# A change to a kernel

A Trainium2 kernel in Tile for eight cores. Each change is traced through the code before it is run; then its result is given, and at the end why.

## The inputs

From the reference program:

~~~python
D_MODEL = 1024
BATCH = 1
SEQ = 1024
DEPTH = 1
N_MIXERS = 2
N_FNET_LAYERS = (DEPTH + N_MIXERS - 1) // N_MIXERS
N_SSD_LAYERS = DEPTH // N_MIXERS
LN_EPS = 1e-5
DEEPNORM_ALPHA = (2.0 * DEPTH) ** 0.25
DEEPNORM_BETA = (8.0 * DEPTH) ** -0.25
FN_WIDTH = D_MODEL
FN_GROUPS = 8
FN_GROUP_DIM = FN_WIDTH // FN_GROUPS
SSM_EXPAND = 2
D_INNER = SSM_EXPAND * D_MODEL
HEAD_DIM = 64
N_SSM_HEADS = D_INNER // HEAD_DIM
SSM_GROUPS = 8
HEADS_PER_GROUP = N_SSM_HEADS // SSM_GROUPS
D_STATE = 128
SSM_CONV = 5
CHUNK = 128
CONV_DIM = D_INNER + 2 * SSM_GROUPS * D_STATE
D_IN_PROJ = D_INNER + CONV_DIM + 2 * N_SSM_HEADS
D_FF = 2816
FF_CONV = 3
kernel_name = "bidir_fnet_ssd_hybrid_deepnorm"
~~~

The reference program's inputs, by name, type and shape, before any split over the cores:

~~~text
x: bfloat16 [1, 1024, 1024]
emb_ln_g: bfloat16 [1024]
emb_ln_b: bfloat16 [1024]
fn_w_in: bfloat16 [1, 1024, 1024]
fn_b_in: bfloat16 [1, 1024]
fn_w_out: bfloat16 [1, 1024, 1024]
fn_b_out: bfloat16 [1, 1024]
ssd_w_in: bfloat16 [0, 1024, 6208]
ssd_conv_w: bfloat16 [0, 5, 4096]
ssd_conv_b: bfloat16 [0, 4096]
ssd_a_log_fwd: bfloat16 [0, 32]
ssd_a_log_bwd: bfloat16 [0, 32]
ssd_dt_bias_fwd: bfloat16 [0, 32]
ssd_dt_bias_bwd: bfloat16 [0, 32]
ssd_d: bfloat16 [0, 32]
ssd_norm_g: bfloat16 [0, 2048]
ssd_w_out: bfloat16 [0, 2048, 1024]
ln_tok_g: bfloat16 [1, 1024]
ln_tok_b: bfloat16 [1, 1024]
ff_w_up: bfloat16 [1, 1024, 5632]
ff_conv_w: bfloat16 [1, 3, 5632]
ff_conv_b: bfloat16 [1, 5632]
ff_w_down: bfloat16 [1, 2816, 1024]
ln_ffn_g: bfloat16 [1, 1024]
ln_ffn_b: bfloat16 [1, 1024]
~~~

## The kernel

This version passes the check below. Lines that stand in the diff are not repeated here, as marked.

~~~python
# ... lines 1 to 4 stand in the diff
from concourse import mybir
from concourse.libnrt import PhysicalAddress, get_dma_mask_from_physical, logical_to_physical_core_id
BF = mybir.dt.bfloat16
F32 = mybir.dt.float32
ALU = mybir.AluOpType
ACTF = mybir.ActivationFunctionType
ENG = mybir.EngineType
G = [list(range(8))]
ALPHA = 2.0 ** 0.25
EPS = 1e-5
N = 1024
NS = 129
FS = 352
KP = [128, 128, 96]
def input_shard_spec():
    return {}
def _tables():
    rows = np.zeros((8, 128), np.int64)
    for t in range(8):
        rows[t, 0:64] = 64 * t + np.arange(64)
        rows[t, 64:128] = 961 - 64 * t + np.arange(64)
    rows[0, 127] = 512
    n = rows.reshape(-1)
    tab = np.zeros((8, N, NS), np.float64)
    rs = np.zeros((8, NS), np.float64)
    for c in range(8):
        k = 64 * c + np.arange(64)
        ph = 2 * np.pi * ((n[:, None] * k[None, :]) % N) / N
        tab[c, :, 0:64] = np.cos(ph)
        tab[c, :, 65:129] = np.sin(ph)
    tab[0, :, 64] = np.where(n % 2 == 0, 1.0, -1.0) - 1.0
    rs[0, 0] = N
    rs[0, 64] = -N
    tab /= 32.0
    rs /= 32.0
    t = tab.reshape(8, 8, 128, NS).transpose(0, 2, 1, 3).reshape(8, 128, 8 * NS)
    r = np.broadcast_to(rs[:, None, :], (8, 128, NS))
    t = np.concatenate([t, r], axis=2).reshape(8 * 128, 9 * NS)
    c = np.arange(128)
# ... lines 44 to 50 stand in the diff
    sel[:, 3, 128:256] = 1.0
    sel[:, 4, 256:384] = 1.0
    sel[:, 5, 384:512] = ALPHA
    sel[:, 6, 512:640] = 1.0
    sel[:, 7, 640:768] = 1.0
    sel[:, 2, 768:] = rs
    bf = ml_dtypes.bfloat16
    return t.astype(bf), ct.astype(bf), pm, sel.reshape(64, -1).astype(bf)
def kernel(tc, ins, outs):
    nc = tc.nc
    V, S, P, T, SY = nc.vector, nc.scalar, nc.gpsimd, nc.tensor, nc.sync
    x = ins["x"][0]
    w_in = ins["fn_w_in"][0]
    w_out = ins["fn_w_out"][0]
    w_up = ins["ff_w_up"][0]
    w_dn = ins["ff_w_down"][0]
    cw = ins["ff_conv_w"][0]
    cb = ins["ff_conv_b"][0]
    out = outs[0][0]
    t_np, ct_np, pm_np, sel_np = _tables()
    seq_tab = nc.inline_tensor(t_np, name="seq_tab")
    ch_tab = nc.inline_tensor(ct_np, name="ch_tab")
    pm_tab = nc.inline_tensor(pm_np, name="pm_tab")
    sel_tab = nc.inline_tensor(sel_np, name="sel_tab")
    def dep(a, b, why):
        tc.add_manual_dep(a.ins, b.ins.name,
                          mybir.DependencyInfo(mybir.DependencyClass.Sync, mybir.DependencyReason.DATA), reason=why)
    with (
        tc.sbuf_pool(name="sb", bufs=1) as sb,
# ... lines 80 to 89 stand in the diff
        xh = sb.tile([128, 8, 1024], BF, name="xh")
        rows8 = sb.tile([8, 1024], BF, name="rows8")
        cwt = sb.tile([4, 2, FS], BF, name="cwt")
# ... lines 93 to 99 stand in the diff
        hA = [sb.tile([128, 8, 2, 64], BF, name=f"hA{i}") for i in range(4)]
        hB = [sb.tile([128, 8, 4, 64], BF, name=f"hB{i}") for i in range(2)]
        gsend = [[sb.tile([KP[p], 8, 64], BF, name=f"gs{h}{p}") for p in range(3)] for h in range(2)]
        grecv = [[sb.tile([KP[p], 8, 64], BF, name=f"gr{h}{p}") for p in range(3)] for h in range(2)]
# ... lines 104 to 111 stand in the diff
            SY.dma_start(out=xt[0:64, 2 * m:2 * m + 2, :],
                         in_=x[128 * m:128 * m + 128, :].rearrange("(a p) d -> p a d", p=64))
            if m == 0:
                SY.dma_start(out=xt[64:128, 1, :], in_=x[897:961, :])
                SY.dma_start(out=xt[64:127, 0, :], in_=x[961:1024, :])
                SY.dma_start(out=xt[127:128, 0, :], in_=x[512:513, :])
            else:
                b = 961 - 64 * (2 * m + 1)
                SY.dma_start(out=xt[64:128, 2 * m:2 * m + 2, :][:, ::-1, :],
                             in_=x[b:b + 128, :].rearrange("(a p) d -> p a d", p=64))
        load_pair(1)
        pida = S.partition_id()
# ... lines 124 to 140 stand in the diff
            P.dma_start(out=rows8[i:i + 1, :], in_=src.rearrange("(a b) -> a b", a=1))
        for k in range(8):
            SY.dma_start(out=wi[:, k, :], in_=w_in[k * 128:(k + 1) * 128, :])
        pid = SY.partition_id()
        for h in range(2):
            for q in range(4):
                SY.dma_start(out=wo[:, h, 2 * q:2 * q + 2, :],
# ... lines 148 to 158 stand in the diff
            for gv in range(2):
                V.memset(hpA[p][gv][:, 0:1], 0.0)
        for p in range(2):
            for gv in range(2):
                V.memset(hpB[p][gv][:, 513:514], 0.0)
                V.memset(yb[p][gv][:, 512:513], 0.0)
        ident = ctab[:, 3, :]
        def rstd_of(r, ve):
            P.tensor_tensor(r, ve, mhalf[:], ALU.pow)
        sc = sb.tile([128, 8, 8], F32, name="sc")
        scw = sb.tile([128, 6, 4], F32, name="scw")
        YT = sb.tile([128, 8, NS], BF, name="YT")
        HT = sb.tile([128, 9, NS], BF, name="HT")
        fT = sb.tile([128, 8, 128], BF, name="fT")
        r1 = sb.tile([128, 1024], BF, name="r1")
        xoh = sb.tile([128, 1024], BF, name="xoh")
        g0bc = sb.tile([128, 1024], BF, name="g0bc")
# ... lines 176 to 181 stand in the diff
        so6 = st.tile([128, 2, 6], F32, name="s6")
        for i in range(2):
            V.bn_stats(so6[:, i, :], xo[:, i * 512:(i + 1) * 512])
        mvo = st.tile([128, 2], F32, name="mv")
        V.bn_aggr(mvo[:], so6[:].rearrange("p a b -> p (a b)"))
        veo = st.tile([128, 1], F32, name="ve")
        V.tensor_scalar(veo[:], mvo[:, 1:2], EPS, None, ALU.add)
# ... lines 189 to 231 stand in the diff
                    S.activation(xh[:, s, :], xt[:, s, :], ACTF.Identity, scale=stall[:, s, 1:2],
                                 bias=stall[:, s, 2:3])
                elif s == 1:
                    S.activation(xh[:, s, 0:512], xt[:, s, 0:512], ACTF.Identity, scale=stall[:, s, 1:2],
                                 bias=stall[:, s, 2:3])
                    V.tensor_scalar(xh[:, s, 512:1024], xt[:, s, 512:1024], stall[:, s, 0:1], stall[:, s, 1:2],
                                    ALU.subtract, ALU.mult)
                else:
                    V.tensor_scalar(xh[:, s, :], xt[:, s, :], stall[:, s, 0:1], stall[:, s, 1:2],
                                    ALU.subtract, ALU.mult)
# ... lines 242 to 261 stand in the diff
            for k in range(8):
# ... lines 263 to 302 stand in the diff
            V.tensor_scalar(ve[:], mv[:, 1:2], EPS, None, ALU.add)
            rs_ = st.tile([128, 1], F32, name="rstd")
# ... lines 305 to 317 stand in the diff
                if k % 2:
# ... lines 319 to 334 stand in the diff
                                                     repeat="R p a f -> S p R a f", local_sem=loc)
                ag.append(cc.last_trigger)
                cc.wait_inc(cc.sems[i], inc, acquire=[hA[i][:]])
            for i in range(2):
                inc = cc.remote_dma_broadcast_einops(hB[i][:], hown[:, 1, 4 * i:4 * i + 4, :],
                                                     remote_sem=cc.sems[4 + i], repeat="R p a f -> S p R a f",
# ... lines 341 to 354 stand in the diff
                ups[h, p] = [pu.tile([128, 512], F32, name=f"up{gv}") for gv in range(2)]
                for k in range(8):
                    rhs = hA[k // 2][:, :, k % 2, :] if h == 0 else hB[k // 4][:, ::-1, k % 4, :]
                    for gv in range(2):
                        T.matmul(ups[h, p][gv][:K, :], wu[:, k, gv, p * 128:p * 128 + K], rhs,
                                 start=(k == 0), stop=(k == 7))
            def evac(h, p):
# ... lines 362 to 374 stand in the diff
                    for k in range(8):
                        T.matmul(ups[0, p][gv][:K, 0:1], wu[:, k, gv, p * 128:p * 128 + K],
                                 hB[k // 4][:, 0, k % 4, 63:64], start=(k == 0), stop=(k == 7), skip_group_check=True)
                    V.tensor_copy(hpA[p][gv][:K, 513:514], ups[0, p][gv][:K, 0:1])
            def glu(h, p):
                K = KP[p]
                for gv in range(2):
# ... lines 382 to 388 stand in the diff
                                           ALU.mult, ALU.add)
                ys = yb[p % 2]
                sg = wk.tile([128, 513], BF, name="sg")
                S.activation(sg[:K, :], ys[0][:K, :], ACTF.Silu)
                gs = gsend[h][p]
                if h == 0:
                    V.tensor_tensor(gs[:].rearrange("p a b -> p (a b)"), sg[:K, 0:512], ys[1][:K, 0:512], ALU.mult)
                else:
                    V.tensor_tensor(gs[:, ::-1, :], sg[:K, 1:513].rearrange("p (a b) -> p a b", b=64),
                                    ys[1][:K, 1:513].rearrange("p (a b) -> p a b", b=64), ALU.mult)
                    V.tensor_tensor(gs[:, 0, 63:64], sg[:K, 0:1], ys[1][:K, 0:1], ALU.mult)
                sem = cc.sems[6 + h * 3 + p]
# ... lines 401 to 434 stand in the diff
                V.scalar_tensor_tensor(ve[:], ms[:, 1:2], EPS, m2[:], ALU.add, ALU.subtract)
# ... lines 436 to 508 stand in the diff
~~~

## The check

Each version is built for the chip and then run in the instruction-level simulator with its race detector on. The run must end, and the outputs must be finite and agree with the reference within bounds. A version can fail by a data race, a semaphore race, a deadlock, NaN or inf, wrong values, a read of memory that it has not written, or a refusal by the build. The simulator fills memory that was never written with NaN and refuses most reads of bytes that still belong to an earlier tile. Tile gives a tile its slot at its first write; tiles of one tag take their slots in the order in which the code first writes them, while other ready work may be reordered; a deadlock over slots is found when the kernel is built.

## Change 1, to the kernel above

~~~diff
--- before.py
+++ after.py
@@ -1,4 +1,5 @@
 import math
+from contextlib import ExitStack
 import numpy as np
 import ml_dtypes
 import concourse.bass as bass
@@ -44,7 +45,8 @@
     ph = 2 * np.pi * ((c[:, None] * c[None, :]) % 128) / 128
     s = 1 / math.sqrt(128.0)
     ct = np.concatenate([np.cos(ph) * s, np.sin(ph) * s, -np.sin(ph) * s, np.eye(128)], axis=1)
-    pm = (0.5 * (c[:, None] % 64 == c[None, :] % 64)).astype(np.float32)
+    pm = np.concatenate([0.5 * (c[:, None] % 64 == c[None, :] % 64), 0.25 * (c[:, None] % 32 == c[None, :] % 32)],
+                        axis=1).astype(np.float32)
     sel = np.zeros((8, 8, 6 * 128 + NS), np.float64)
     sel[:, 0, 0:128] = 1.0
     sel[:, 1, 128:256] = ALPHA
@@ -80,10 +82,11 @@
         tc.sbuf_pool(name="wk", bufs=2) as wk,
         tc.sbuf_pool(name="st", bufs=4) as st,
         tc.manual_schedule(),
+        ExitStack() as es,
     ):
         tab = sb.tile([128, 9, NS], BF, name="tab")
         ctab = sb.tile([128, 4, 128], BF, name="ctab")
-        pmt = sb.tile([128, 128], F32, name="pmt")
+        pmt = sb.tile([128, 2, 128], F32, name="pmt")
         sel = sb.tile([8, 6 * 128 + NS], BF, name="sel")
         xo = sb.tile([128, 1024], BF, name="xo")
         xt = sb.tile([128, 8, 1024], BF, name="xt")
@@ -93,7 +96,7 @@
         wi = sb.tile([128, 8, 1024], BF, name="wi")
         wo = sb.tile([128, 2, 8, 512], BF, name="wo")
         wu = sb.tile([128, 8, 2, FS], BF, name="wu")
-        wd = [sb.tile([128, 8, 1024], BF, name=f"wd{p}") for p in range(2)] + [xh]
+        wd = [xt, sb.tile([128, 8, 1024], BF, name="wd1"), xh]
         dm = sb.tile([128, 512], BF, name="dm")
         mhalf = sb.tile([128, 1], F32, name="mhalf")
         hown = sb.tile([128, 2, 8, 64], BF, name="hown")
@@ -104,8 +107,8 @@
         hpA = [[sb.tile([128, 514], BF, name=f"hpA{p}{gv}") for gv in range(2)] for p in range(3)]
         hpB = [[sb.tile([128, 514], BF, name=f"hpB{p}{gv}") for gv in range(2)] for p in range(2)]
         yb = [[sb.tile([128, 513], BF, name=f"y{p}{gv}") for gv in range(2)] for p in range(2)]
-        oall = [xt[:, 0:4, :].rearrange("p a (b c) -> p (a b) c", b=2),
-                xt[:, 4:8, :].rearrange("p a (b c) -> p (a b) c", b=2)]
+        oA = sb.tile([128, 8, 512], BF, name="oA")
+        oB = [sb.tile([128, 8, 256], BF, name=f"oB{i}") for i in range(2)]
         so = sb.tile([128, 3], F32, name="so")
         stall = sb.tile([128, 8, 3], F32, name="stall")
         def load_pair(m):
@@ -124,17 +127,16 @@
         S.dma_start(out=xo[0:64, :], in_=x[bass.ds(pida * 64, 64), :])
         S.dma_start(out=xo[64:127, :], in_=x[bass.ds(961 - pida * 64, 63), :])
         S.dma_start(out=xo[127:128, :], in_=x[bass.ds(1024 - ((pida + 7) % 8 + 1) * 64, 1), :])
+        S.preload_act_table_set("silu_and_others")
         S.dma_start(out=tab[:], in_=seq_tab[bass.ds(pida * 128, 128), :].rearrange("p (a b) -> p a b", b=NS))
         S.dma_start(out=sel[:], in_=sel_tab[bass.ds(pida * 8, 8), :])
         S.dma_start(out=cwt[0:3, :, :],
                     in_=cw.rearrange("t (g f) -> t g f", g=2)[:, :, bass.ds(pida * FS, FS)])
         S.dma_start(out=cwt[3:4, :, :],
                     in_=cb.rearrange("(a g f) -> a g f", a=1, g=2)[:, :, bass.ds(pida * FS, FS)])
-        S.preload_act_table_set("silu_and_others")
+        SY.dma_start(out=ctab[:], in_=ch_tab[:, :].rearrange("p (a b) -> p a b", b=128))
         for m in (2, 3, 0):
             load_pair(m)
-            if m == 2:
-                SY.dma_start(out=ctab[:], in_=ch_tab[:, :].rearrange("p (a b) -> p a b", b=128))
         for i, nm in enumerate(["emb_ln_g", "emb_ln_b", "fn_b_in", "fn_b_out", "ln_tok_g", "ln_tok_b",
                                 "ln_ffn_g", "ln_ffn_b"]):
             src = ins[nm][:] if i < 2 else ins[nm][0]
@@ -148,11 +150,9 @@
                              in_=w_out[q * 256:(q + 1) * 256, h * 512:(h + 1) * 512]
                              .rearrange("(k p) f -> p k f", p=128))
         wup = w_up.rearrange("(k p) (g f) -> p k g f", p=128, g=2)
-        def load_wu(p):
-            return [SY.dma_start(out=wu[:, :, gv, p * 128:p * 128 + KP[p]],
-                                 in_=wup[:, :, gv, bass.ds(pid * FS + p * 128, KP[p])]) for gv in range(2)]
-        load_wu(0)
-        load_wu(1)
+        for k in range(8):
+            SY.dma_start(out=wu[:, k, :, :], in_=wup[:, k, :, bass.ds(pid * FS, FS)])
+        SY.dma_start(out=pmt[:], in_=pm_tab[:, :].rearrange("p (a b) -> p a b", a=2))
         V.memset(dm[:], 0.25)
         V.memset(mhalf[:], -0.5)
         for p in range(3):
@@ -176,6 +176,9 @@
         g1bc = sb.tile([128, 1024], BF, name="g1bc")
         g2h = sb.tile([128, 512], BF, name="g2h")
         b2h = sb.tile([128, 512], BF, name="b2h")
+        g2q = sb.tile([128, 256], BF, name="g2q")
+        b2q = sb.tile([128, 256], BF, name="b2q")
+        ab1 = sb.tile([128, 1024], BF, name="ab1")
         xh1 = sb.tile([128, 1024], BF, name="xh1")
         r2 = sb.tile([128, 1024], BF, name="r2")
         rsf = sb.tile([128, NS], F32, name="rsf")
@@ -189,43 +192,57 @@
         V.tensor_copy(so[:, 0:1], mvo[:, 0:1])
         nmu = st.tile([128, 1], F32, name="nmu")
         V.tensor_scalar(nmu[:], mvo[:, 0:1], -1.0, None, ALU.mult)
-        rstd_of(so[:, 1:2], veo[:])
-        P.tensor_tensor(so[:, 2:3], so[:, 1:2], nmu[:], ALU.mult)
         with tc.collective(replica_groups=G, shared_outs=[stall[:]], sems=1) as cc:
+            rstd_of(so[:, 1:2], veo[:])
+            P.tensor_tensor(so[:, 2:3], so[:, 1:2], nmu[:], ALU.mult)
             inc = cc.remote_dma_broadcast_einops(stall[:], so[:], remote_sem=cc.sems[0], repeat="R p f -> S p R f")
             cc.wait_inc(cc.sems[0], inc, acquire=[stall[:]])
+        shared = [t[:] for t in hA + hB + grecv[0] + grecv[1] + [oA] + oB]
+        cc = es.enter_context(tc.collective(replica_groups=G, shared_outs=shared, sems=16))
         with tc.psum_pool(name="pa", bufs=1) as pa:
+            def bank(tag, dt=F32):
+                return pa.tile([128, 512 if dt is F32 else 1024], dt, name="b" + tag, tag=tag)
             def warm(dst, n, rhs=None):
                 for _ in range(n):
                     T.matmul(dst, dm[:, 0:128], dm[:] if rhs is None else rhs, start=True, stop=True,
                              skip_group_check=True)
-            zw = pa.tile([128, 2, 512], F32, name="zw", tag="Z")
-            Yp = pa.tile([128, 3, 512], F32, name="Yp", tag="Y")
-            psm = pa.tile([128, 3, 1024], BF, name="psm", tag="H")
+            zw = bank("Z0")
+            Yp = [bank(f"Y{i}") for i in range(3)]
+            psm = bank("H0", BF)
             def yslot(t, j):
-                return t[:, j // 3, (j % 3) * NS:(j % 3 + 1) * NS]
-            def bcast(parts):
-                z = pa.tile([128, 2, 512], F32, name="zb", tag="Z")
+                return t[j // 3][:, (j % 3) * NS:(j % 3 + 1) * NS]
+            def bview(t, n=3):
+                return t[:, 0:n * NS].rearrange("p (a c) -> p a c", c=NS)
+            def bcast(h, parts):
+                z = bank(f"Z{h}")
                 for (o, l, r) in parts:
                     T.matmul(o(z), l, r, start=True, stop=True, skip_group_check=True)
                 return z
-            warm(zw[:, 0, :], 4, xt[:, 4, 0:512])
+            def brow(dst, c0, h):
+                z = bcast(h, [(lambda z: z[:], sel[:, c0:c0 + 128], rows8[:, h * 512:(h + 1) * 512])])
+                S.copy(dst[:, h * 512:(h + 1) * 512], z[:])
+            def bsplit(dst, c0, h, m):
+                w = 1024 * m // 128
+                z = bcast(h, [(lambda z, q=q: z[q * m:q * m + m, 0:w], sel[:, c0:c0 + m],
+                               rows8[:, q * w:(q + 1) * w]) for q in range(128 // m)])
+                S.copy(dst[:], z[:, 0:w])
+            warm(zw[:], 12)
             for k in range(8):
-                T.transpose(psm[:, 0, k * 8:k * 8 + 8], rows8[:, k * 128:(k + 1) * 128], ident[0:8, 0:8])
+                T.transpose(psm[:, k * 8:k * 8 + 8], rows8[:, k * 128:(k + 1) * 128], ident[0:8, 0:8])
             for gv in range(2):
                 for p in range(3):
                     j = gv * 3 + p
-                    T.transpose(psm[:KP[p], 0, 64 + j * 4:68 + j * 4], cwt[:, gv, p * 128:p * 128 + KP[p]],
+                    T.transpose(psm[:KP[p], 64 + j * 4:68 + j * 4], cwt[:, gv, p * 128:p * 128 + KP[p]],
                                 ident[0:4, 0:4])
-            warm(zw[:, 0, :], 7, xt[:, 7, 0:512])
-            z = bcast([(lambda z, h=h: z[:, h, :], sel[:, 0:128], rows8[:, h * 512:(h + 1) * 512])
-                       for h in range(2)])
+            brow(g0bc, 0, 0)
+            brow(g0bc, 0, 1)
+            warm(bank("Z0")[:], 10)
             V.tensor_copy(rsf[:], tab[:, 8, :])
-            V.tensor_copy(sc[:].rearrange("p a b -> p (a b)"), psm[:, 0, 0:64])
-            V.tensor_copy(scw[:, 0:2].rearrange("p a b -> p (a b)"), psm[:, 0, 64:72])
-            V.tensor_copy(scw[:, 3:5].rearrange("p a b -> p (a b)"), psm[:, 0, 76:84])
-            V.tensor_copy(scw[:96, 2, :], psm[:96, 0, 72:76])
-            V.tensor_copy(scw[:96, 5, :], psm[:96, 0, 84:88])
+            V.tensor_copy(sc[:].rearrange("p a b -> p (a b)"), psm[:, 0:64])
+            V.tensor_copy(scw[:, 0:2].rearrange("p a b -> p (a b)"), psm[:, 64:72])
+            V.tensor_copy(scw[:, 3:5].rearrange("p a b -> p (a b)"), psm[:, 76:84])
+            V.tensor_copy(scw[:96, 2, :], psm[:96, 72:76])
+            V.tensor_copy(scw[:96, 5, :], psm[:96, 84:88])
             order = [2, 3, 4, 5, 6, 7, 0, 1]
             for i, s in enumerate(order):
                 if s in (4, 7):
@@ -242,20 +259,23 @@
                 for d in range(8):
                     T.matmul(yslot(Yp, d), xh[:, s, d * 128:(d + 1) * 128], tab[:, s, :],
                              start=(i == 0 and d % 3 == 0), stop=(i == 7), skip_group_check=True)
-            for b, nt in ((0, 3), (2, 2)):
-                V.tensor_tensor(YT[:, 3 * b:3 * b + nt, :], Yp[:, b, 0:nt * NS].rearrange("p (a c) -> p a c", c=NS),
+            def yevac(b, nt):
+                V.tensor_tensor(YT[:, 3 * b:3 * b + nt, :], bview(Yp[b], nt),
                                 sc[:, 3 * b:3 * b + nt, 0:1].to_broadcast([128, nt, NS]), ALU.mult)
-            for d in (3, 4, 5):
-                S.activation(YT[:, d, :], yslot(Yp, d), ACTF.Copy, scale=sc[:, d, 0:1])
-            for sl in (slice(0, 3), slice(3, 6), slice(6, 8)):
+            def yfix(sl):
                 for col in (0, 64):
                     V.scalar_tensor_tensor(YT[:, sl, col], sc[:, sl, 1], rsf[:, col:col + 1], YT[:, sl, col],
                                            ALU.mult, ALU.add)
-            S.copy(g0bc[:, 0:512], z[:, 0, :])
-            S.copy(g0bc[:, 512:1024], z[:, 1, :])
+            for d in (3, 4, 5):
+                S.activation(YT[:, d, :], yslot(Yp, d), ACTF.Copy, scale=sc[:, d, 0:1])
+            yevac(0, 3)
+            yfix(slice(0, 3))
+            yfix(slice(3, 6))
+            yevac(2, 2)
+            yfix(slice(6, 8))
             V.tensor_scalar(xoh[:], xo[:], so[:, 0:1], so[:, 1:2], ALU.subtract, ALU.mult)
             V.scalar_tensor_tensor(r1[:], xoh[:], ALPHA, g0bc[:], ALU.mult, ALU.mult)
-            Hp = pa.tile([128, 3, 512], F32, name="Hp", tag="H")
+            Hp = [bank(f"H{i}") for i in range(3)]
             for c in range(8):
                 T.matmul(yslot(Hp, c), rows8[:, c * 128:(c + 1) * 128], sel[:, 768:768 + NS],
                          start=(c % 3 == 0), stop=False, skip_group_check=True)
@@ -263,40 +283,46 @@
                 for c in range(8):
                     T.matmul(yslot(Hp, c), wi[:, k, c * 128:(c + 1) * 128], YT[:, k, :],
                              start=False, stop=(k == 7), skip_group_check=True)
-                if k == 2:
-                    z = bcast([(lambda z, h=h: z[:, h, :], sel[:, 256:384], rows8[:, h * 512:(h + 1) * 512])
-                               for h in range(2)])
-                    S.copy(g1bc[:, 0:512], z[:, 0, :])
-                    S.copy(g1bc[:, 512:1024], z[:, 1, :])
-                if k == 4:
-                    z = bcast([(lambda z, h=h, j=j: z[h * 64:h * 64 + 64, j, :],
-                                sel[:, 512 + j * 128:512 + j * 128 + 64], rows8[:, h * 512:(h + 1) * 512])
-                               for j in range(2) for h in range(2)])
-                    S.copy(g2h[:], z[:, 0, :])
-                    S.copy(b2h[:], z[:, 1, :])
-            S.copy(HT[:, 0:3, :], Hp[:, 0, 0:3 * NS].rearrange("p (a c) -> p a c", c=NS))
-            V.tensor_copy(HT[:, 3:6, :], Hp[:, 1, 0:3 * NS].rearrange("p (a c) -> p a c", c=NS))
-            S.copy(HT[:, 6:8, :], Hp[:, 2, 0:2 * NS].rearrange("p (a c) -> p a c", c=NS))
-            ff = pa.tile([128, 3, 512], F32, name="ff", tag="Y")
-            f1 = ff[:, 0, :].rearrange("p (a b) -> p a b", b=64)
-            f2 = ff[:, 1, :].rearrange("p (a b) -> p a b", b=64)
-            T.matmul(f1, ctab[:, 0, :], HT[:, 0:8, 0:64], start=True, stop=False)
-            T.matmul(f1, ctab[:, 2, :], HT[:, 0:8, 65:129], start=False, stop=True)
-            V.tensor_copy(fT[:, :, 0:64], f1)
-            T.matmul(f2, ctab[:, 0, :], HT[:, 0:8, 0:64], start=True, stop=False)
-            T.matmul(f2[:, :, 0], ctab[:, 0, :], HT[:, 0:8, 64], start=False, stop=False, skip_group_check=True)
-            T.matmul(f2, ctab[:, 1, :], HT[:, 0:8, 65:129], start=False, stop=True)
-            S.copy(fT[:, :, 64:128], f2[:, :, ::-1])
-            z = pa.tile([128, 2, 512], F32, name="z", tag="Z")
+                if k in (1, 2):
+                    brow(g1bc, 256, k - 1)
+                if k in (3, 4):
+                    brow(ab1, 384, k - 3)
+                if k == 5:
+                    bsplit(g2h, 512, 0, 64)
+                    bsplit(b2h, 640, 1, 64)
+                if k == 6:
+                    bsplit(g2q, 512, 0, 32)
+                    bsplit(b2q, 640, 1, 32)
+            z = [bank(f"Z{h}") for h in range(2)]
+            for h in range(2):
+                hs = slice(h * 512, (h + 1) * 512)
+                T.matmul(z[h][:], sel[:, 128:256], rows8[:, hs], start=True, stop=False)
+                T.matmul(z[h][:], ident, r1[:, hs], start=False, stop=False)
+            S.copy(HT[:, 0:3, :], bview(Hp[0]))
+            V.tensor_copy(HT[:, 3:6, :], bview(Hp[1]))
+            S.copy(HT[:, 6:8, :], bview(Hp[2], 2))
+            fa, fb, fc = (bank(f"Y{i}") for i in range(3))
+            f1 = [fa[:, 0:384].rearrange("p (a b) -> p a b", b=64), fc[:, 0:128].rearrange("p (a b) -> p a b", b=64)]
+            f2 = [fb[:, 0:384].rearrange("p (a b) -> p a b", b=64),
+                  fc[:, 128:256].rearrange("p (a b) -> p a b", b=64)]
+            for i, (a, b) in enumerate(((0, 3), (3, 6), (6, 8))):
+                o1 = f1[0][:, a:b, :] if i < 2 else f1[1]
+                o2 = f2[0][:, a:b, :] if i < 2 else f2[1]
+                st1 = i != 1
+                T.matmul(o1, ctab[:, 0, :], HT[:, a:b, 0:64], start=st1, stop=False, skip_group_check=True)
+                T.matmul(o1, ctab[:, 2, :], HT[:, a:b, 65:129], start=False, stop=True, skip_group_check=True)
+                T.matmul(o2, ctab[:, 0, :], HT[:, a:b, 0:64], start=(i == 0), stop=False, skip_group_check=True)
+                T.matmul(o2[:, :, 0], ctab[:, 0, :], HT[:, a:b, 64], start=False, stop=False, skip_group_check=True)
+                T.matmul(o2, ctab[:, 1, :], HT[:, a:b, 65:129], start=False, stop=True, skip_group_check=True)
+            V.tensor_copy(fT[:, 0:6, 0:64], f1[0])
+            S.copy(fT[:, 0:6, 64:128], f2[0][:, :, ::-1])
+            V.tensor_copy(fT[:, 6:8, 0:64], f1[1])
+            V.tensor_copy(fT[:, 6:8, 64:128], f2[1][:, :, ::-1])
             s6 = st.tile([128, 2, 6], F32, name="s6")
             for h in range(2):
-                hs = slice(h * 512, (h + 1) * 512)
-                T.matmul(z[:, h, :], sel[:, 128:256], rows8[:, hs], start=True, stop=False)
-                T.matmul(z[:, h, :], ident, r1[:, hs], start=False, stop=False)
-            for h in range(2):
                 for g in range(8):
-                    T.matmul(z[:, h, :], fT[:, g, :], wo[:, h, g, :], start=False, stop=(g == 7))
-                V.bn_stats(s6[:, h, :], z[:, h, :])
+                    T.matmul(z[h][:], fT[:, g, :], wo[:, h, g, :], start=False, stop=(g == 7))
+                V.bn_stats(s6[:, h, :], z[h][:])
             mv = st.tile([128, 2], F32, name="mv")
             V.bn_aggr(mv[:], s6[:].rearrange("p a b -> p (a b)"))
             ve = st.tile([128, 1], F32, name="ve")
@@ -305,13 +331,12 @@
             rstd_of(rs_[:], ve[:])
             nm = st.tile([128, 1], F32, name="nm")
             V.scalar_tensor_tensor(nm[:], mv[:, 0:1], -1.0, rs_[:], ALU.mult, ALU.mult)
-            V.tensor_scalar(xh1[:, 0:512], z[:, 0, :], mv[:, 0:1], rs_[:], ALU.subtract, ALU.mult)
-            S.activation(xh1[:, 512:1024], z[:, 1, :], ACTF.Identity, scale=rs_[:], bias=nm[:])
-            dz = pa.tile([128, 3, 512], F32, name="dz", tag="Y")
-            warm(dz[:, 0, :], 5)
-            tp = pa.tile([128, 3, 1024], BF, name="tp", tag="H")
+            S.activation(xh1[:, 512:1024], z[1][:], ACTF.Identity, scale=rs_[:], bias=nm[:])
+            V.tensor_scalar(xh1[:, 0:512], z[0][:], mv[:, 0:1], rs_[:], ALU.subtract, ALU.mult)
+            warm(bank("Y0")[:], 6)
+            tpt = [bank(t, BF) for t in ("H0", "H2", "H1", "Y2")]
             for k in range(8):
-                tpk = tp[:, k // 4, (k % 4) * 128:(k % 4 + 1) * 128]
+                tpk = tpt[k % 2 + 2 * (k // 4)][:, (k // 2 % 2) * 128:(k // 2 % 2 + 1) * 128]
                 T.transpose(tpk, xh1[:, k * 128:(k + 1) * 128], ident)
                 o = hown[:, :, k, :]
                 i_ = tpk.rearrange("p (a b) -> p a b", b=64)
@@ -319,16 +344,14 @@
                     S.activation(o, i_, ACTF.Identity, scale=sc[:, k, 4:5], bias=sc[:, k, 5:6])
                 else:
                     V.tensor_scalar(o, i_, sc[:, k, 4:5], sc[:, k, 5:6], ALU.mult, ALU.add)
-            warm(dz[:, 1, :], 5)
+            warm(bank("Y1")[:], 6)
             V.scalar_tensor_tensor(r2[:], xh1[:], ALPHA, g1bc[:], ALU.mult, ALU.mult)
-        SY.dma_start(out=pmt[:], in_=pm_tab[:, :])
-        shared = [t[:] for t in hA + hB + grecv[0] + grecv[1]] + [xt[:]]
+            V.tensor_tensor(r2[:], r2[:], ab1[:], ALU.add)
         with (
-            tc.collective(replica_groups=G, shared_outs=shared, sems=15) as cc,
             tc.psum_pool(name="pd", bufs=1, reuse_waits="tile") as pd,
-            tc.psum_pool(name="pu", bufs=3, reuse_waits="tile") as pu,
+            tc.psum_pool(name="pu", bufs=2, reuse_waits="tile") as pu,
         ):
-            loc = cc.sems[14]
+            loc = cc.sems[15]
             ag = []
             for i in range(4):
                 inc = cc.remote_dma_broadcast_einops(hA[i][:], hown[:, 0, 2 * i:2 * i + 2, :], remote_sem=cc.sems[i],
@@ -341,14 +364,15 @@
                                                      local_sem=loc)
                 ag.append(cc.last_trigger)
                 cc.wait_inc(cc.sems[4 + i], inc, acquire=[hB[i][:]])
-            for d_ in load_wu(2):
-                dep(d_, ag[5], "weights behind the gather")
             for p in range(3):
                 for q in range(4):
                     d_ = SY.dma_start(out=wd[p][:KP[p], 2 * q:2 * q + 2, :],
                                       in_=w_dn.rearrange("(r f) d -> f r d", f=FS)
                                       [p * 128:p * 128 + KP[p], 2 * q:2 * q + 2, :])
-            acc = [pd.tile([128, 512], F32, name=f"acc{h}") for h in range(2)]
+                    if p == 0 and q == 0:
+                        dep(d_, ag[5], "weights behind the gather")
+            acc = [pd.tile([128, 512], F32, name=f"acc{h}") for h in range(3)]
+            pstat = pd.tile([128, 512], F32, name="pstat")
             ups = {}
             def up_main(h, p):
                 K = KP[p]
@@ -362,13 +386,21 @@
                 K = KP[p]
                 for gv in range(2):
                     u = ups[h, p][gv]
+                    j = gv * 3 + p
+                    y = yb[p % 2][gv]
                     if h == 0:
                         S.copy(hpA[p][gv][:K, 1:513], u[:K, :])
+                        S.activation(y[:K, 0:512], u[:K, :], ACTF.Identity, scale=scw[:K, j, 1:2],
+                                     bias=scw[:K, j, 3:4])
                     else:
                         hp = hpB[p % 2][gv]
                         S.copy(hp[:K, 2:513], u[:K, 0:511])
-                        S.copy(hp[:K, 0:1], hpA[p][gv][:K, 512:513])
-                        S.copy(hp[:K, 1:2], u[:K, 511:512])
+                        S.activation(y[:K, 1:512], u[:K, 0:511], ACTF.Identity, scale=scw[:K, j, 1:2],
+                                     bias=scw[:K, j, 3:4])
+                        V.tensor_copy(hp[:K, 1:2], u[:K, 511:512])
+                        V.tensor_copy(hp[:K, 0:1], hpA[p][gv][:K, 512:513])
+                        V.tensor_scalar(y[:K, 0:1], hp[:K, 1:2], scw[:K, j, 1:2], scw[:K, j, 3:4],
+                                        ALU.mult, ALU.add)
             def halo(p):
                 K = KP[p]
                 for gv in range(2):
@@ -382,7 +414,6 @@
                     j = gv * 3 + p
                     hp = hpA[p][gv] if h == 0 else hpB[p % 2][gv]
                     y = yb[p % 2][gv]
-                    V.tensor_scalar(y[:K, 0:512], hp[:K, 1:513], scw[:K, j, 1:2], scw[:K, j, 3:4], ALU.mult, ALU.add)
                     V.scalar_tensor_tensor(y[:K, 0:512], hp[:K, 0:512], scw[:K, j, 0:1], y[:K, 0:512],
                                            ALU.mult, ALU.add)
                     V.scalar_tensor_tensor(y[:K, 0:512], hp[:K, 2:514], scw[:K, j, 2:3], y[:K, 0:512],
@@ -401,34 +432,38 @@
                 inc = cc.remote_dma_broadcast_einops(grecv[h][p][:], gs[:], remote_sem=sem,
                                                      rearrange="R p S f -> S p R f", local_sem=loc)
                 cc.wait_inc(sem, inc, acquire=[grecv[h][p][:]])
-            def down_init(h):
-                for d in range(2):
-                    o = acc[h][d * 64:d * 64 + 64, :]
-                    T.matmul(o, sel[:, 384:448], rows8[:, d * 512:(d + 1) * 512], start=True, stop=False,
-                             skip_group_check=True)
-                    T.matmul(o, ident[:, h * 64:h * 64 + 64], r2[:, d * 512:(d + 1) * 512], start=False, stop=False,
-                             skip_group_check=True)
-            def down(h, p):
+            BT = [(0, 0, 64), (1, 0, 32), (1, 32, 32)]
+            def down_init(b):
+                h, o, m = BT[b]
+                w = 8 * m
+                for q in range(128 // m):
+                    T.matmul(acc[b][q * m:q * m + m, 0:w], ident[:, h * 64 + o:h * 64 + o + m],
+                             r2[:, q * w:(q + 1) * w], start=True, stop=False, skip_group_check=True)
+            def down(b, p):
+                h, o, m = BT[b]
+                w = 8 * m
                 K = KP[p]
                 for r in range(8):
-                    for d in range(2):
-                        T.matmul(acc[h][d * 64:d * 64 + 64, :], grecv[h][p][:, r, :],
-                                 wd[p][:K, r, d * 512:(d + 1) * 512], start=False, stop=(p == 2 and r == 7),
+                    for q in range(128 // m):
+                        T.matmul(acc[b][q * m:q * m + m, 0:w], grecv[h][p][:, r, o:o + m],
+                                 wd[p][:K, r, q * w:(q + 1) * w], start=False, stop=(p == 2 and r == 7),
                                  skip_group_check=True)
-            def stats(h):
+            def stats(b):
+                w = 8 * BT[b][2]
                 s6 = st.tile([128, 6], F32, name="s6f")
-                V.bn_stats(s6[:], acc[h][:])
+                V.bn_stats(s6[:], acc[b][:, 0:w])
                 mv = st.tile([128, 2], F32, name="mv")
                 V.bn_aggr(mv[:], s6[:])
                 V.scalar_tensor_tensor(mv[:, 1:2], mv[:, 0:1], mv[:, 0:1], mv[:, 1:2], ALU.mult, ALU.add)
                 return mv
-            def pair(mv):
-                pst = pu.tile([128, 512], F32, name="up0")
-                T.matmul(pst[:, 0:2], pmt[:], mv[:], start=True, stop=True)
-                return pst
-            def finish(h, pst):
+            def pair(b, mv):
+                T.matmul(pstat[:, 2 * b:2 * b + 2], pmt[:, int(b > 0), :], mv[:], start=True, stop=True)
+                return pstat[:, 2 * b:2 * b + 2]
+            def finish(b, pst):
+                w = 8 * BT[b][2]
+                g2, b2, oo = (g2h, b2h, oA) if b == 0 else (g2q, b2q, oB[b - 1])
                 ms = st.tile([128, 2], F32, name="ms")
-                V.tensor_copy(ms[:], pst[:, 0:2])
+                V.tensor_copy(ms[:], pst)
                 m2 = st.tile([128, 1], F32, name="m2")
                 V.tensor_tensor(m2[:], ms[:, 0:1], ms[:, 0:1], ALU.mult)
                 ve = st.tile([128, 1], F32, name="ve")
@@ -436,73 +471,89 @@
                 rs_ = st.tile([128, 1], F32, name="rstd")
                 rstd_of(rs_[:], ve[:])
                 o = wk.tile([128, 512], F32, name="o")
-                V.scalar_tensor_tensor(o[:], acc[h][:], ms[:, 0:1], g2h[:], ALU.subtract, ALU.mult)
-                V.scalar_tensor_tensor(oall[h][:, 0, :], o[:], rs_[:], b2h[:], ALU.mult, ALU.add)
-            def send(h):
-                sem = cc.sems[12 + h]
+                V.scalar_tensor_tensor(o[:, 0:w], acc[b][:, 0:w], ms[:, 0:1], g2[:], ALU.subtract, ALU.mult)
+                V.scalar_tensor_tensor(oo[:, 0, :], o[:, 0:w], rs_[:], b2[:], ALU.mult, ALU.add)
+            def send(b):
+                oo = oA if b == 0 else oB[b - 1]
+                sem = cc.sems[12 + b]
                 for arm in tc.SwitchCoreId([ENG.Pool], n=128):
                     r = arm.logical % 8
                     base = arm.logical - r
                     dst = logical_to_physical_core_id(base, arm.node_id_4)
                     if r:
                         pa_ = PhysicalAddress.from_phys(dst)
-                        cc.remote_dma(oall[h][:, r, :], oall[h][:, 0, :], remote_sem=sem, pid=pa_.pnc,
+                        cc.remote_dma(oo[:, r, :], oo[:, 0, :], remote_sem=sem, pid=pa_.pnc,
                                       routing_id=pa_.rid,
                                       dma_engine_mask=get_dma_mask_from_physical(int(arm) % 128, dst))
                     else:
                         n = sum(bin(get_dma_mask_from_physical(
                             logical_to_physical_core_id(base + q, arm.node_id_4), dst)).count("1")
                             for q in range(1, 8))
-                        cc.wait_entry_barrier(synchronizes=[xt[:]])
-                        cc.wait_inc(sem, n, acquire=[xt[:]])
-            def store(h):
-                for d in range(2):
-                    o = oall[h][d * 64:d * 64 + 64]
-                    cs = slice(d * 512, (d + 1) * 512)
-                    if h == 0:
-                        SY.dma_start(out=out[0:512, cs].rearrange("(r p) f -> p r f", p=64), in_=o[:, :, :])
-                    else:
-                        SY.dma_start(out=out[513:961, cs].rearrange("(r p) f -> p r f", p=64)[:, ::-1, :],
-                                     in_=o[:, 1:8, :])
-                        SY.dma_start(out=out[961:1024, cs], in_=o[0:63, 0, :])
-                        SY.dma_start(out=out[512:513, cs], in_=o[63:64, 0, :])
-            down_init(0)
-            down_init(1)
+                        cc.wait_entry_barrier(synchronizes=[oo[:]])
+                        cc.wait_inc(sem, n, acquire=[oo[:]])
+            def store(b):
+                eng = [SY, S]
+                if b == 0:
+                    for q in range(2):
+                        eng[q].dma_start(out=out[0:512, q * 512:q * 512 + 512].rearrange("(r p) f -> p r f", p=64),
+                                         in_=oA[q * 64:q * 64 + 64, :, :])
+                    return
+                n = 32 if b == 1 else 31
+                for q in range(4):
+                    cs = slice(q * 256, q * 256 + 256)
+                    dv = out[512:1024, cs].rearrange("(r p) f -> p r f", p=64)[:, ::-1, :]
+                    o0 = 1 + (b - 1) * 32
+                    eng[q % 2].dma_start(out=dv[o0:o0 + n], in_=oB[b - 1][q * 32:q * 32 + n, :, :])
+                if b == 2:
+                    ov = oB[1][31::32, :, :]
+                    SY.dma_start(out=out[512:513, :].rearrange("r (q f) -> q r f", q=4), in_=ov[:, 0:1, :])
+                    S.dma_start(out=out[576::64, :].rearrange("r (q f) -> q r f", q=4)[:, ::-1, :],
+                                in_=ov[:, 1:8, :])
             up_main(0, 0)
             evac(0, 0)
             up_main(0, 1)
             halo(0)
+            glu(0, 0)
             evac(0, 1)
-            glu(0, 0)
+            for b in range(3):
+                down_init(b)
+            halo(1)
             up_main(0, 2)
-            halo(1)
+            glu(0, 1)
+            halo(2)
             evac(0, 2)
-            glu(0, 1)
             up_main(1, 0)
-            halo(2)
+            glu(0, 2)
             evac(1, 0)
-            glu(0, 2)
             up_main(1, 1)
+            glu(1, 0)
             evac(1, 1)
-            glu(1, 0)
             up_main(1, 2)
+            glu(1, 1)
             evac(1, 2)
-            glu(1, 1)
             glu(1, 2)
             for p in range(3):
                 down(0, p)
             mv0 = stats(0)
             down(1, 0)
-            p0 = pair(mv0)
+            down(1, 1)
+            p0 = pair(0, mv0)
             finish(0, p0)
             send(0)
-            down(1, 1)
             down(1, 2)
             store(0)
             mv1 = stats(1)
-            p1 = pair(mv1)
+            down(2, 0)
+            down(2, 1)
+            p1 = pair(1, mv1)
             finish(1, p1)
             send(1)
             store(1)
+            down(2, 2)
+            mv2 = stats(2)
+            p2 = pair(2, mv2)
+            finish(2, p2)
+            send(2)
+            store(2)
             cc.wait_inc(loc, 12 * nc.gpsimd.remote_dma_broadcast_local_sem_inc,
                         acquire_for_writing=[hown[:]] + [g[:] for g in gsend[0] + gsend[1]], block_collective=True)
~~~

### Trace

**Step 1. Hunks in order.**
- `ExitStack` imported. `pm` becomes [128, 256], `pmt` [128, 2, 128].
- `wd[0]` becomes `xt`. `oA`, `oB` replace the views of `xt`.
- Activation preload, `ctab`, `wu` and `pmt` loads move.
- New `g2q`, `b2q`, `ab1`.
- `so` statistics move into the first collective. The second is opened early with 16 semaphores.
- Pool `pa` becomes eight one-bank tags: Z0, Z1, Y0 to Y2, H0 to H2. Broadcasts, `f1`/`f2` and transposes are re-laid.
- `pd` holds three `acc` and `pstat`; `pu` drops to two buffers.
- `evac` writes the centre tap into `yb`; `glu` loses it.
- The tail is split into three blocks (`BT`); `store` uses two queues.
- The call order of `up_main`, `halo`, `evac`, `glu` changes.

**Step 2. Space.** Removed: `wd0`, 16384 bytes per partition. Added: `oA` 8192, `oB` 8192, `pmt` 512, `g2q` and `b2q` 1024, `ab1` 2048. Growth is 3584 bytes. The printed tiles sum to about 200,000 bytes. The Trainium skill's SBUF page gives about 208 KiB usable, 212,992 bytes. Room remains. PSUM: `pa` has 8 banks; later `pd` 4 plus `pu` 2 × 2 make 8. It fits exactly.

**Step 3. Slots of `pa`.** Z0 goes to `zw`, `brow` half 0, a warm, `brow` at k=1 and k=3, `bsplit` at k=5 and k=6, then `z[0]`. Each earlier tile's last reader is written before the next tile's first matmul. H0 goes `psm`, `Hp[0]`, `tpt[0]`; the `psm` copies precede `Hp`. Y2 goes `Yp[2]`, `fc`, `tpt[3]`, with the `fc` readers before the transposes. No cycle.

**Step 4. Does the shared bank `fc` accumulate properly?** At i=0, `o1` and `o2` start in `fa` and `fb`. At i=1 neither starts; columns 192:384 hold bits cleared at i=0, so they overwrite. At i=2, `st1` is true and `o1` clears the whole bank of `fc`; `o2` at columns 128:256 with `start=(i == 0)` false finds clear bits and overwrites, then adds. This is the PSUM page's first idiom for groups on disjoint columns. Correct.

**Step 5. Transposes.** `k % 2 + 2 * (k // 4)` gives tiles 0,1,0,1,2,3,2,3, offsets 0,0,128,128,0,0,128,128. All eight are distinct, and the reader uses the same `tpk`.

**Step 6. Broadcast rows.** `sel` columns 384:512 carry ALPHA on row 5, so `ab1` is ALPHA·ln_tok_b, which the old `down_init` added. It now enters by `V.tensor_tensor(r2[:], r2[:], ab1[:], ALU.add)`. `bsplit` with m=32 writes partitions 0, 32, 64, 96 and 256 columns, which matches `g2q`.

**Step 7. Reuse of `xt` as `wd[0]`.** The weight DMA is written after every read of `xt` in the normalisation, so the tracked write-after-read holds.

**Step 8. Semaphores.** 0–3 and 4–5 gather, `6 + h * 3 + p` gives 6–11, `12 + b` gives 12–14, `loc` is 15. Sixteen in all, none shared by two meanings. `loc` counts 4 + 2 + 6 = 12 broadcasts, as waited.

**Step 9. Blocks of the tail.** For b=1: m=32, w=256, q=0..3, lhsT `ident[:, 64:96]`, output quadrant q. `pmt[:, 1, :]` averages four partitions with 0.25. `pair(1)` clears bits of `pstat`, not data, and block 0's values are read already.

Store: `dv` at rank r is row 960 − 64r + p, while token i is 961 − 64r + i, so p = i + 1. b=1 takes 1..32, b=2 takes 33..63. Token 63 goes to 512 for rank 0 and 960, …, 576 for ranks 1..7; `out[576::64]` reversed agrees.

**Step 10. Unwritten `oA` on cores 1 to 7?** Only core 0 receives slots 1..7. `store` runs on every core, and on the others `oA[:, 1:8, :]` has no printed writer, where `xt` formerly held x. Their `out` would get NaN there. The earlier code put x rows there on those cores and passed, so values on those cores appear not to be compared. Whether the DMA read itself is objected to is not settled by the printed lines. This stays open as a possible failure.

**Step 11. The `yb` slots.** `evac(0, 2)` writes `yb[0]` after `glu(0, 0)`; `evac(1, 0)` after `glu(0, 2)`; `evac(1, 1)` after `glu(0, 1)`; `evac(1, 2)` after `glu(1, 0)`. No value is overwritten early. For h=1, `y[:, 1:512]` takes `u[:, 0:511]`, equal to `hp[2:513]`, and `y[:, 0:1]` takes `hp[1:2]`; the centres match the old line.

**Step 12. Order of `halo` and `evac`.** `halo(p)` reuses column 0 of the up bank: `T.matmul(ups[0, p][gv][:K, 0:1], ...)` with `start=(k == 0)`, using `hB[k // 4][:, 0, k % 4, 63:64]`, the token of row 512. Is column 0 always evacuated first?
- p=0: `up_main(0, 0)`, `evac(0, 0)`, …, `halo(0)`. Yes.
- p=1: `evac(0, 1)`, three `down_init`, `halo(1)`. Yes.
- p=2: `up_main(0, 2)`, `glu(0, 1)`, `halo(2)`, `evac(0, 2)`. No.

In the old order `evac(0, 2)` came well before `halo(2)`. Now the halo matmul overwrites column 0 with token 512's projection. Tile orders accesses as written, so there is no race: the overwrite is ordered and final.

Then `S.copy(hpA[p][gv][:K, 1:513], u[:K, :])` puts token 512 into slot 1, and the `S.activation` into `y[:K, 0:512]` gives token 0 the wrong centre tap. Column 513 is right, since its copy also reads column 0.

Columns 1:512 survive, because the start clears bits and not data, and no later matmul adds there.

**Step 13. Extent.** Feature tile p=2 has 96 of each core's 352 features, for both gate and value: 768 of 2816. Token 0's centre tap and token 1's left tap use the wrong projection. Output rows 0 and 1 change by a sizeable part of the feed-forward branch; the rest are untouched. All values stay finite.

**Step 14. Weighing.** Step 12 is certain on every schedule and yields finite wrong rows. The open item of step 10 could show as NaN on other cores. The narrow extent, two rows, leaves some chance that a loose bound lets it through. The forecast is wrong values in rows 0 and 1 from `halo(2)` placed before `evac(0, 2)`.

Verdict before the run: it gives wrong values (chance of passing: 14 in 100).

### Result

The version read memory that it had not written, or went out of bounds.

~~~text
concourse.bass_interp.WorkerFailure: Worker process crashed during simulation: 2 (exit code 1), 3 (exit code 1), 4 (exit code 1), 5 (exit code 1), 6 (exit code 1), 7 (exit code 1), 8 (exit code 1)
Worker 2 raised RuntimeError: Attempt to read data for sbuf tensor oA_153 (id: 54) accessed memory that's partially uninitialized
(The other workers' errors are in this exception's `raised`, and on stderr.)
~~~

## Trying a fix

Step 10 found it: workers 2 to 8 failed, and worker 2 names `oA_153`, whose slots 1 to 7 only core 0 receives. `oB` has the same gap. Here the zeros are written before the collective opens. Step 12's order, `halo(2)` before `evac(0, 2)`, is mended too.

~~~diff
--- before.py
+++ after.py
@@ -156,4 +156,6 @@
         V.memset(dm[:], 0.25)
         V.memset(mhalf[:], -0.5)
+        for t_ in [oA] + oB:
+            V.memset(t_[:, 1:8, :], 0.0)
         for p in range(3):
             for gv in range(2):
@@ -521,6 +523,6 @@
             up_main(0, 2)
             glu(0, 1)
+            evac(0, 2)
             halo(2)
-            evac(0, 2)
             up_main(1, 0)
             glu(0, 2)
~~~

Every slot that `store` reads is now written on every core, and column 0 is evacuated before the halo matmul. No space or semaphore is added. The main risk is a race on core 0 between the memsets and the peers' sends; it should be closed because the buffers are in `shared_outs` and are written before the collective opens. A fault in the re-laid tail could still have been hidden by the early crash. Chance of passing: 80 in 100.

The patched version passed the check.

The run confirms that the patched version passes; it was not run on a chip. For `oA` and `oB` the memsets only quiet the check: cores 1 to 7 now store zeros there. Zeros are not the only cure: a `store` limited to core 0 would need none. The second hunk puts `evac(0, 2)` before `halo(2)` and so removes the overwrite that step 12 read, but no run tested that hunk alone.

## Why change 1 failed

The rule is the check's own: a plain DMA's read of SBUF memory that was not written, as in `store`, fails, whatever becomes of the value. `store` has no core test, and before the change `load_pair` had filled the aliased `xt` on every core. A chip would likely only copy leftover bytes into the outputs of cores that do not gather; that was not run. The second rule: a column whose value is still needed must be evacuated before a later matmul overwrites it.

The trace in hindsight. Step 10 reached the place, then let it go: "Whether the DMA read itself is objected to is not settled by the printed lines." The check's text settles it by listing "a read of memory that it has not written" as a failure of its own, so whether the outputs of cores 1 to 7 are compared was beside the point. The `send` arms and the unguarded `store` were enough to forecast the failure. Step 14 repeated the slip by expecting NaN.

Step 12 read the order correctly: in the failing version `halo(2)` overwrites column 0 before `evac(0, 2)` reads it. Step 13's count of 768 of 2816 features is right, but its "sizeable part" was never measured, and the bounds are not printed. The crash came before any comparison of values, and the patched version reorders the two calls, so no printed run shows whether the check would have caught the overwrite. Step 14 put this possible failure ahead of a certain unwritten read.

To carry over. When a gather buffer stops aliasing a tile that every core fills, list for each core which slots are written before any unguarded store reads the whole buffer. In this check an unwritten slot fails at the read, whether or not that core's output matters.
